# A change to a kernel

A Trainium2 kernel in raw Bass. Each change is traced through the code before it is run; then its result is given, and at the end why.

## The inputs

From the reference program:

~~~python
D_MODEL = 1024
BATCH = 1
SEQ = 256
DEPTH = 2
D_MIX = D_MODEL
SB_HEAD_DIM = 64
SB_HEADS = (D_MIX // 2) // SB_HEAD_DIM
SB_WIDTH = SB_HEADS * SB_HEAD_DIM
SB_BLOCK = 128
GLA_HEADS = 4
GLA_DV = (D_MIX // 2) // GLA_HEADS
GLA_DK = GLA_DV // 2
GLA_K_WIDTH = GLA_HEADS * GLA_DK
GLA_V_WIDTH = GLA_HEADS * GLA_DV
GLA_RANK = 16
GLA_GATE_NORM = 16.0
GLA_CHUNK = 64
D_IN_PROJ = 3 * SB_WIDTH + 2 * GLA_K_WIDTH + 2 * GLA_V_WIDTH + GLA_RANK
N_GROUPS = 4
EXPERTS_PER_GROUP = 8
TOP_K_IN_GROUP = 2
D_EXPERT = 256
N_MOD = 6
EPS = 1e-6
GRID_W = 64
ROPE_THETA = 10000.0
NEG_INF = -1e30
Q_BLOCK = 128
MLA_HEADS = 4
MLA_Q_RANK = 192
MLA_KV_RANK = 128
MLA_NOPE_DIM = 64
MLA_ROPE_DIM = 32
MLA_V_DIM = 64
DIFF_HEADS = 4
DIFF_QK_DIM = 32
DIFF_V_DIM = 64
SWA_Q_HEADS = 4
SWA_KV_HEADS = 2
SWA_GROUP = SWA_Q_HEADS // SWA_KV_HEADS
SWA_HEAD_DIM = 64
WINDOW = 128
SWA_BLOCK = 128
NA_HEADS = 4
NA_HEAD_DIM = 64
NA_ROWS_MAX = 8
NA_COLS = 16
D_FF = 4 * D_MODEL
def setup_inputs(seed=0):
    out = dict(first_inputs(seed))
    for name, value in second_inputs(seed + 1).items():
        if name != "x":
            out[name + "_2"] = value
    return out
def setup_inputs(seed=0):
    import zlib
    import numpy as np
    out = dict(_drawn_inputs(seed))
    spreads = {}
    factors = {'norm_mix': 2.989,
     'b_gk': 2.969,
     'q_gain': 8.0,
     'k_gain': 5.098,
     'gla_gain': 5.491,
     'b_router_grp': 24.198,
     'b_router_exp': 17.467,
     'mla_q_norm_g_2': 13.916,
     'diff_lambda_k1_2': 2.923,
     'diff_lambda_q2_2': 4.029,
     'diff_lambda_k2_2': 8.0,
     'diff_subln_g_2': 8.728,
     'swa_sinks_2': 8.0,
     'norm_ffn': 5.751,
     'mla_kv_norm_g_2': 3.412,
     'na_rpb_2': 4.207,
     'out_g_mla_2': 6.679,
     'out_g_swa_2': 5.666,
     'out_g_na_2': 6.193,
     'norm2_g_2': 3.384}
    for name, (base, spread) in spreads.items():
        noise = np.random.default_rng([zlib.crc32(name.encode()), seed]).standard_normal(out[name].shape)
        drawn = base * np.exp(spread * noise) if base else spread * noise
        out[name] = __import__('jax').numpy.asarray(drawn.astype(out[name].dtype))
    for name, factor in factors.items():
        out[name] = (out[name] * factor).astype(out[name].dtype)
    return out
~~~

## The kernel

This version passes the check below. Parts that the changes do not touch are left out, as marked.

~~~python
import math
from contextlib import ExitStack
import numpy as np
import concourse.bass as bass
from concourse import mybir
F32 = mybir.dt.float32
F32R = mybir.dt.float32r
U32 = mybir.dt.uint32
ALU = mybir.AluOpType
ACT = mybir.ActivationFunctionType
AX = mybir.AxisListType
EPS = 1e-6
NEG = -1e30
RING = 4
SPLIT = 3
CH = 2048
def layout(parts):
    at, n = {}, 0
    for name, w in parts:
        at[name] = (n, w)
        n += w
    return at, n
CONSTS = [("ident", 128), ("tri", 128), ("neg1", 128), ("mneg", 128), ("keep", 128), ("glam", 128),
          ("swa", 512), ("nam", 64), ("cos32", 32), ("sin32", 32), ("cos64", 64), ("sin64", 64),
          ("reset", 256), ("iota8", 8), ("ones", 128), ("stri", 128), ("slot", 128)]
# ... lines 26 to 32 stand in the diff
C_AT, C_N = layout(CONSTS)
P_AT, P_N = layout(PARAMS)
class Eng:
    def __init__(self, sem):
        self.sem, self.n, self.items = sem, 0, []
    def op(self, fn, *waits, inc=True, chain=True):
        w = [t for t in waits if t is not None]
        if chain and self.n:
            w.append((self.sem, self.n))
        if inc:
            self.n += 1
        self.items.append((w, fn, self.sem if inc else None, 1))
        return (self.sem, self.n)
    def dma(self, fn, sem, value, *waits):
        self.items.append(([t for t in waits if t is not None], fn, sem, 16))
        return (sem, value)
    def begin(self, sem):
        self.outer = (self.items, self.n, self.sem)
        self.items, self.n, self.sem = [], 0, sem
    def end(self, flag, wait, at=None):
        body = self.items
        self.items, self.n, self.sem = self.outer
# ... lines 55 to 59 left out
    def now(self):
        return (self.sem, self.n) if self.n else None
    def replay(self, eng, items=None):
        seen = {}
        for waits, fn, sem, by in self.items if items is None else items:
            if waits == "if":
                flag, wait, body = fn, sem, by
                eng.wait_ge(*wait)
                seen[wait[0]] = max(seen.get(wait[0], 0), wait[1])
# ... lines 69 to 79 left out
            if sem is not None:
                ins.then_inc(sem, by)
def program(nc, a, out, plan):
    ctx = ExitStack()
    with ctx:
        base = (nc.sbuf_base + 63) // 64 * 64
        top = [base]
        ctx.enter_context(nc.sbuf_tensor("fence", [128, (nc.sbuf_usable_end - base) // 4 - 32], F32))
        def sb(name, shape, dt=F32, at=None):
            if at is None:
                at = top[0]
                top[0] += (int(np.prod(shape[1:])) * 4 + 31) // 32 * 32
                assert top[0] <= nc.sbuf_usable_end
            return nc.alloc_sbuf_tensor_at(name, shape, dt, offset=at)
        def sem(name):
            return ctx.enter_context(nc.semaphore(name))
        ring = sb("ring", [128, RING, CH])
# ... lines 97 to 111 stand in the diff
        A_N = (nc.sbuf_usable_end - top[0]) // 128 * 32
        ur = sb("ur", [128, U_N], F32R, at=top[0])
        ar = sb("ar", [128, A_N], F32, at=top[0])
        hT = tuple(hh[:, q, :].rearrange("p (k n) -> p k n", k=8) for q in range(2))
        ps = ctx.enter_context(nc.psum_tensor("ps", [128, 8, 512], F32))
        PE, DV, AC, PO, SP = (Eng(sem(f"e_{n}")) for n in ("pe", "dve", "act", "pool", "sp"))
        ENG = (PE, DV, AC, PO)
        def C(name):
            o, w = C_AT[name]
            return cst[:, o:o + w]
        def PR(name, rows=128):
# ... lines 123 to 132 stand in the diff
                return v.rearrange("p (a b c) -> p a b c", b=dims[1], c=dims[2])
            if len(dims) == 4:
                return v.rearrange("p (a b c d) -> p a b c d", b=dims[1], c=dims[2], d=dims[3])
            return v
        def bc(ap, axis, n):
            v = ap.unsqueeze(axis)
            shape = list(v.shape)
            shape[axis] = n
            return v.to_broadcast(shape)
        def V(name, *args, w=(), **kw):
            return DV.op(lambda e: getter(e, name)(*args, **kw), *w)
# ... lines 144 to 147 left out
            "copy": lambda e: e.tensor_copy, "tt": lambda e: e.tensor_tensor, "ts": lambda e: e.tensor_scalar,
            "stt": lambda e: e.scalar_tensor_tensor, "red": lambda e: e.tensor_reduce,
            "scan": lambda e: e.tensor_tensor_scan, "recip": lambda e: e.reciprocal, "memset": lambda e: e.memset,
            "cpred": lambda e: e.copy_predicated, "max": lambda e: e.max, "maxidx": lambda e: e.max_index,
        })
        def G(name, *args, w=(), **kw):
            return PO.op(lambda e: getter(e, name)(*args, **kw), *w)
        def A(out_, in_, func, w=(), **kw):
            return AC.op(lambda e: e.activation(out_, in_, func, **kw), *w)
        def acopy(out_, in_, w=()):
            return AC.op(lambda e: e.activation(out_, in_, ACT.Copy), *w)
        def mm(out_, pairs, w=()):
            t, n = None, len(pairs)
            for i, (l, r) in enumerate(pairs):
                t = PE.op(lambda e, l=l, r=r, i=i: e.matmul(out_, l, r, start=(i == 0), stop=(i == n - 1)),
                          *(w if i == 0 else ()), inc=(i == n - 1), chain=False)
            return t
        def mm1(out_, l, r, start, stop, w=(), inc=False):
            return PE.op(lambda e: e.matmul(out_, l, r, start=start, stop=stop, skip_group_check=True), *w,
                         inc=inc, chain=False)
        def parts3(l, r):
            return [(l[0], r[0]), (l[0], r[1]), (l[1], r[0])]
        def tr(out_, in_, w=(), inc=True):
# ... lines 171 to 181 stand in the diff
                for i in range(b, b + n):
                    self.freed[i] = None
                return b, w
            def put(self, b, n, *tokens):
                for i in range(b, b + n):
                    self.freed[i] = [t for t in tokens if t is not None]
        pb = Banks()
        class Stream:
            def __init__(self):
# ... lines 191 to 196 stand in the diff
                size = int(np.prod(dims))
                tile = ring[0:parts, slot, 0:size]
                self.plan.append((tile, dims, split, parts, size))
                self.raw_free.append(None)
                v = tile.rearrange("p (a b) -> p a b", b=dims[1]) if len(dims) == 2 else tile
                waits = [lambda: self.raw_free[n - RING]] if n >= RING else []
                self.toks.append(SP.dma(lambda e: e.dma_start(v, src), self.sems[slot], 16 * (n // RING + 1), *waits))
            def prepare(self):
                while self.ready < len(self.plan) and self.ready < self.at + SPLIT:
                    n = self.ready
                    tile, dims, split, parts, size = self.plan[n]
# ... lines 208 to 213 stand in the diff
                        self.n_spl += 1
                        self.spl_of[n] = s
                        hi, lo = spl[0:parts, s, 0, 0:size], spl[0:parts, s, 1, 0:size]
                        t = AC.op(lambda e, hi=hi, tile=tile: e.activation(hi, tile, ACT.Copy), self.toks[n], *self.spl_free[s], chain=False)
# ... lines 218 to 224 left out
            def next(self):
                n = self.at
                self.at += 1
                self.prepare()
                return (*self.tiles[n], n)
            def free(self, n, tok):
# ... lines 231 to 235 left out
        W = Stream()
        def barrier():
            toks = [e.now() for e in ENG]
            for e in ENG:
# ... lines 240 to 245 stand in the diff
            nonlocal n_ld
            n_ld += 16
            SP.dma(lambda e: e.dma_start(dst, src), s_ld, n_ld, *waits)
# ... lines 249 to 256 left out
        def rstd(dst, ss, dim, w=()):
            n = dst.shape[-1]
            G("ts", dst, ss, 1.0 / dim, EPS, ALU.mult, ALU.add, w=w)
            return G("tt", dst, dst, mh[:, 0:n], ALU.pow)
        def norm(w=()):
            t = None
            for i in range(2):
                t = A(xn[:, i, :], x[:, i, :], ACT.Square, accum_out=st[:, i:i + 1], w=w)
            t = rstd(st[:, 2:4], st[:, 0:2], 1024, w=[t])
            for i in range(2):
                t = V("ts", xn[:, i, :], x[:, i, :], st[:, 2 + i:3 + i], None, ALU.mult, w=[t])
            return t
        def norm_T(stage, gain, shift=None):
            return to_T(xn, stage, gain, shift, [norm()])
# ... lines 271 to 273 left out
        def to_T(src, stage, gain, shift, w, split=True):
            toks = []
            for k2 in range(4):
                b, bw = pb.get()
                for kk in range(2):
                    for i in range(2):
                        t = tr(ps[:, b, kk * 256 + i * 128:kk * 256 + i * 128 + 128],
                               src[:, i, 2 * k2 + kk::8], w=[*w, *bw])
                for kk in range(2):
                    k = 2 * k2 + kk
                    u = A(stage[:, k, :], ps[:, b, kk * 256:kk * 256 + 256], ACT.Identity, scale=gain[:, k:k + 1],
                          **({} if shift is None else {"bias": shift[:, k:k + 1]}), w=[t])
                pb.put(b, 1, u)
                if split:
                    ks = slice(2 * k2, 2 * k2 + 2)
                    u = V("copy", hT[0][:, ks, :], stage[:, ks, :], w=[u])
                    u = V("tt", hT[1][:, ks, :], stage[:, ks, :], hT[0][:, ks, :], ALU.subtract)
                toks.append(u)
            return toks[-1:]
# ... lines 293 to 310 left out
        def colsT(cn, w, bank=None):
# ... lines 312 to 314 left out
            for half in range(2):
                tile, tok, n = W.next()
                for m in range(cn // 128):
                    for k in range(4):
                        kk = 4 * half + k
                        pr = parts3([v[:, k, m * 128:(m + 1) * 128] for v in tile], [v[:, kk, :] for v in hT])
# ... lines 321 to 324 left out
                W.free(n, t)
            return b, t
        cc = PR("c")
        t = A(cact[:, 0:8], cc, ACT.Exp, scale=-1.0)
# ... lines 329 to 374 stand in the diff
                return V("tt", xs, xs, p, ALU.add, w=[t])
            tmp = xn[:, i, c * 512:(c + 1) * 512]
            t1 = V("tt", tmp, p, gate[:, g, c * 512:(c + 1) * 512], ALU.mult, w=[t])
            V("tt", xs, xs, tmp, ALU.add)
            return t1
        def cols_plan(wap, c0, cn):
            for half in range(2):
                W.add(rows(wap, c0, cn, 4 * half, 4), 4, cn)
        def out_proj(mix, stage, gain, w, g=None):
            tt = to_T(mix, stage, gain, None, w)
            for c in range(2):
# ... lines 386 to 394 stand in the diff
            barrier()
            proj = carve(0, 2, 2560)
            gqT = carve(5120, 2, 256)
            gkT = carve(5632, 2, 256)
# ... lines 399 to 405 stand in the diff
            P = []
            for c in range(3):
                P += cols(512, th, sink(c))
            b, tm = colsT(512, th)
            t1 = acopy(gqT, ps[:, b, :].rearrange("p (a b) -> p a b", b=256), w=[tm])
            t2 = V("copy", gkT, ps[:, b + 1, :].rearrange("p (a b) -> p a b", b=256), w=[tm])
            pb.put(b, 2, t1, t2)
            for c in range(3, 5):
                P += cols(512, th, sink(c))
            tile, tok, n = W.next()
            b, bw = pb.get()
            tm = mm(ps[0:16, b, 0:256], [(tile[:, k, :], stage[:, k, :]) for k in range(8)], w=[tok, *th, *bw])
# ... lines 418 to 587 stand in the diff
        def moe_plan(l):
            wg, wu, wd = (a[k][l].rearrange("g e a b -> (g e) a b") for k in ("w_gate", "w_up", "w_down"))
            for e in range(33):
                if e < 32:
                    W.add(wg[e].rearrange("(p k) f -> p k f", k=8), 8, 256)
# ... lines 593 to 603 left out
        def rest(l, flag_tok, pos, ew):
            barrier()
            waits = [e.now() for e in ENG]
            order = (PE, DV, AC, PO, SP)
            for e, n in zip(order, ("pe", "dve", "act", "pool", "sp")):
                e.begin(sem(f"r{l}_{n}"))
            s_w = [sem(f"r{l}_w{q}") for q in range(3)]
# ... lines 611 to 670 left out
        def moe(l):
            barrier()
# ... lines 673 to 774 left out
            barrier()
# ... lines 776 to 785 left out
            for e in range(33):
                q, g = e % 2, e // 8
                if e < 32:
# ... lines 789 to 799 left out
                    h_done[q] = gu_free[q] = DV.op(
                        lambda eng, q=q, g=g, e=e: eng.scalar_tensor_tensor(
# ... lines 802 to 840 left out
            barrier()
        s_na = sem("s_na")
# ... lines 843 to 852 left out
        def mix2(l):
            barrier()
# ... lines 855 to 1074 left out
            barrier()
            out_proj(mix, stage, PR(f"m2g{l}"), [t])
            barrier()
# ... lines 1078 to 1085 left out
        def mlp(l):
            barrier()
# ... lines 1088 to 1090 left out
            barrier()
            up_free, u_free, u_done, st_free = [None] * 2, [None] * 3, [None] * 3, [None] * 2
            for c in range(9):
# ... lines 1094 to 1103 left out
                if c:
                    d = c - 1
                    uv = [v.rearrange("p (f n) -> p f n", f=4) for v in uT[d % 3]]
                    for f2 in range(2):
                        tile, tok, n = W.next()
                        for i in range(2):
                            for cc in range(2):
                                for f in range(2):
                                    pr = parts3([v[:, 2 * f2 + f, i * 128:(i + 1) * 128] for v in uv],
                                                [v[:, f, cc * 512:(cc + 1) * 512] for v in tile])
                                    for q, (l_, r_) in enumerate(pr):
                                        first = d == 0 and f2 == 0 and f == 0 and q == 0
                                        last = d == 7 and f2 == 1 and f == 1 and q == 2
                                        tm = mm1(ps[:, 2 * i + cc, :], l_, r_, first, last, w=[tok, u_done[d % 3]],
                                                 inc=(f == 1 and q == 2))
# ... lines 1119 to 1123 left out
            barrier()
        s_out = sem("s_out")
        def final(normed):
            barrier()
            t = DV.now()
            if normed:
# ... lines 1130 to 1134 left out
                for i in range(2):
                    t = V("stt", xn[:, i, :], x[:, i, :], st[:, 2 + i:3 + i], fin, ALU.mult, ALU.mult, w=[t, (s_ld, n_ld)])
            src = xn if normed else x
            tok = SP.dma(lambda e: e.dma_start(out.rearrange("b (i p) d -> p (b i) d", p=128), src[:, :, :]), s_out, 16, t)
# ... lines 1139 to 1145 stand in the diff
            elif what == "mix2":
                mix2_plan(l)
            elif what == "mlp":
# ... lines 1149 to 1155 stand in the diff
            elif what == "mix2":
                mix2(l)
            elif what == "mlp":
# ... lines 1159 to 1162 left out
        def _(eng):
            SP.replay(eng)
        @block.tensor
        def _(eng):
            PE.replay(eng)
        @block.vector
        def _(eng):
            DV.replay(eng)
        @block.scalar
        def _(eng):
            AC.replay(eng)
        @block.gpsimd
        def _(eng):
# ... lines 1176 to 1189 left out
    lo = np.clip(qc - 8, 0, 48)
# ... lines 1191 to 1203 left out
def params(a):
# ... lines 1205 to 1212 left out
    for l in range(2):
        z[f"nm{l}"], z[f"nf{l}"] = pk(a["norm_mix"][l]), pk(a["norm_ffn"][l])
        z[f"bgk{l}"] = a["b_gk"][l].reshape(2, 128).T
        z[f"qg{l}"] = np.tile(a["q_gain"][l], 2).reshape(128, 1)
        z[f"kg{l}"] = np.tile(a["k_gain"][l], 2).reshape(128, 1)
# ... lines 1218 to 1223 stand in the diff
        z[f"mkv{l}"] = a["mla_kv_norm_g_2"][l].reshape(128, 1)
        z[f"m2g{l}"] = pk(np.concatenate([a["out_g_mla_2"][l], np.tile(a["diff_subln_g_2"][l], 4), a["out_g_swa_2"][l],
                                          a["out_g_na_2"][l]]))
# ... lines 1227 to 1251 left out
~~~

## The check

Each version is built for the chip and then run in the instruction-level simulator with its race detector on. The run must end, and the outputs must be finite and agree with the reference within bounds. A version can fail by a data race, a semaphore race, a deadlock, NaN or inf, wrong values, a read of memory that it has not written, or a refusal by the build. The simulator fills memory that was never written with NaN and refuses most reads of bytes that still belong to an earlier tile.

## Change 1, to the kernel above

~~~diff
--- before.py
+++ after.py
@@ -26,7 +26,7 @@
 PARAMS = [("c", 8)]
 for _l in range(2):
     PARAMS += [(f"nm{_l}", 8), (f"nf{_l}", 8), (f"bgk{_l}", 2), (f"qg{_l}", 1), (f"kg{_l}", 1), (f"mg{_l}", 8),
-               (f"rb{_l}", 36), (f"rw{_l}", 288), (f"gk2{_l}", 256)]
+               (f"rb{_l}", 36), (f"rw{_l}", 288), (f"gk2{_l}", 256), (f"bm{_l}", 48)]
 for _l in range(2):
     PARAMS += [(f"n1{_l}", 8), (f"n2{_l}", 8), (f"mq{_l}", 2), (f"mkv{_l}", 1), (f"m2g{_l}", 8), (f"sink{_l}", 4),
                (f"lam{_l}", 128)]
@@ -97,15 +97,17 @@
         x = sb("x", [128, 2, 1024])
         xn = sb("xn", [128, 2, 1024])
         hh = sb("hh", [128, 2, 2048], F32R)
+        hw = sb("hw", [128, 4096], at=top[0] - 4096 * 4)
         spl = sb("spl", [128, SPLIT, 2, CH], F32R)
+        sw = sb("sw", [128, SPLIT * 2 * CH], at=top[0] - SPLIT * 2 * CH * 4)
         cst = sb("cst", [128, C_N])
         prm = sb("prm", [128, P_N])
         gate = sb("gate", [128, 2, 1024])
         modc = sb("modc", [128, 6, 8])
-        bcol = sb("bcol", [128, 48])
         aff = sb("aff", [128, 4, 8])
-        st = sb("st", [128, 256])
+        st = sb("st", [128, 416])
         cact = sb("cact", [128, 24])
+        ccol = sb("ccol", [128, 8, 32])
         ixt = sb("ixt", [128, 2, 8], U32)
         flags = sb("flags", [128, 2, 2], mybir.dt.int32)
         U_N = 9216
@@ -123,10 +125,10 @@
             o, w = P_AT[name]
             return prm[0:rows, o:o + w]
         ident = C("ident")
-        def carve(off, *dims):
+        def carve(off, *dims, of=ar):
             n = int(np.prod(dims))
-            assert off + n <= A_N, (off, n, A_N)
-            v = ar[:, off:off + n]
+            assert off + n <= of.shape[1], (off, n, of.shape)
+            v = of[:, off:off + n]
             if len(dims) == 2:
                 return v.rearrange("p (a b) -> p a b", b=dims[1])
             if len(dims) == 3:
@@ -171,11 +173,11 @@
             k = in_.shape[0]
             return PE.op(lambda e: e.transpose(out_, in_, ident[0:k, 0:k]), *w, inc=inc, chain=False)
         class Banks:
-            def __init__(self):
-                self.at, self.freed = 0, [[] for _ in range(8)]
-            def get(self, n=1, lo=0, hi=8):
-                if self.at < lo or self.at + n > hi:
-                    self.at = lo
+            def __init__(self, lo=0, hi=8):
+                self.lo, self.hi, self.at, self.freed = lo, hi, lo, [[] for _ in range(8)]
+            def get(self, n=1):
+                if self.at + n > self.hi:
+                    self.at = self.lo
                 b = self.at
                 self.at += n
                 w = [t for i in range(b, b + n) for t in self.freed[i]]
@@ -191,6 +193,7 @@
                 self.sems = [sem(f"w{i}") for i in range(RING)]
                 self.plan, self.raw_free, self.toks, self.tiles = [], [], [], []
                 self.at = self.ready = 0
+                self.hold = False
                 self.spl_free, self.n_spl, self.spl_of = [()] * SPLIT, 0, {}
             def add(self, src, *dims, parts=128, split=True):
                 n, slot = len(self.plan), len(self.plan) % RING
@@ -208,6 +211,8 @@
                     def shaped(v):
                         return v.rearrange("p (a b) -> p a b", b=dims[1]) if len(dims) == 2 else v
                     if split:
+                        if self.hold:
+                            return
                         s = self.n_spl % SPLIT
                         if self.spl_free[s] is None:
                             return
@@ -240,6 +245,25 @@
                 e.items.append(([t for t in toks if t is not None], None, None, 0))
             pb.freed = [[] for _ in range(8)]
             pb.at = 0
+        def merge(*gens):
+            live = list(gens)
+            while live:
+                for g in list(live):
+                    try:
+                        next(g)
+                    except StopIteration:
+                        live.remove(g)
+                yield
+        def lanes(*gens):
+            toks = [PE.now(), AC.now(), DV.now()]
+            for e in ENG:
+                e.items.append((toks, None, None, 0))
+            W.hold = True
+            for _ in merge(*gens):
+                pass
+            barrier()
+            W.hold = False
+            W.prepare()
         s_ld = sem("s_ld")
         n_ld = 0
         def load(dst, src, *waits):
@@ -329,46 +353,56 @@
         V("ts", cact[:, 8:16], cact[:, 0:8], 1.0, None, ALU.add, w=[t])
         V("recip", cact[:, 8:16], cact[:, 8:16])
         CACT = V("tt", cact[:, 16:24], cact[:, 8:16], cc, ALU.mult)
-        s_mod = sem("s_mod")
-        n_mod = [0]
-        def ada_plan(l):
-            for c in range(12):
+        V("memset", ccol[:, :, :], 0.0)
+        CACT = V("copy", ccol[:, :, 0:1], cact[:, 16:24].unsqueeze(2))
+        s_mod = [sem(f"s_mod{q}") for q in range(2)]
+        s_gb = sem("s_gb")
+        mod_n, mod_tok = [0, 0], [None, None]
+        def ada_plan(l, blocks):
+            for c in blocks:
                 for half in range(2):
                     W.add(rows(a["w_ada"][l], c * 512, 512, 4 * half, 4), 4, 512, split=False)
-        def ada(l):
-            barrier()
-            mrow = ar[0:1, 0:6144]
-            brow = ar[0:1, 6144:12288]
-            n_mod[0] += 16
-            tb = AC.dma(lambda e: e.dma_start(brow, a["b_ada"][l:l + 1, :]), s_mod, n_mod[0])
-            for c in range(12):
-                b, bw = pb.get()
+        def gate_bias(l):
+            w = DV.now()
+            for g, s in ((0, 2), (1, 5)):
+                t = AC.dma(lambda e, g=g, s=s: e.dma_start(
+                    gate[:, g, :], a["b_ada"][l, s * 1024:(s + 1) * 1024].partition_broadcast(128)),
+                    s_gb, 32 * l + 16 * g + 16, w)
+            return (s_gb, 32 * l + 32)
+        def ada(l, blocks, bank, tb=None):
+            ev = carve(A_N - 1024, 2, 512)
+            free = None
+            for c in blocks:
+                q, (s, h) = c % 2, divmod(c, 2)
                 for half in range(2):
                     tile, tok, n = W.next()
                     for k in range(4):
-                        kk = 4 * half + k
-                        t = mm1(ps[0:1, b, :], cact[:, 16 + kk:17 + kk], tile[:, k, :], kk == 0, kk == 7,
-                                w=[tok, CACT, *bw], inc=(k == 3))
+                        t = mm1(ps[32 * k:32 * k + 32, bank, :], ccol[:, 4 * half + k, :], tile[:, k, :], half == 0, half == 1,
+                                w=[tok, CACT, free], inc=(k == 3))
                     W.free(n, t)
-                cs = slice(c * 512, c * 512 + 512)
-                t = V("tt", mrow[:, cs], ps[0:1, b, :], brow[:, cs], ALU.add, w=[t, tb])
-                pb.put(b, 1, t)
-            for s in range(6):
-                n_mod[0] += 16
-                td = AC.dma(lambda e, s=s: e.dma_start(
-                    modc[:, s, :], mrow[:, s * 1024:(s + 1) * 1024].rearrange("o (p k) -> o p k", k=8)),
-                    s_mod, n_mod[0], t)
-            for g, s in ((0, 2), (1, 5)):
-                for h in range(2):
-                    b, bw = pb.get()
-                    tm = mm(ps[:, b, :], [(C("ones")[0:1, :], mrow[:, s * 1024 + h * 512:s * 1024 + h * 512 + 512])],
-                            w=[t, *bw])
-                    pb.put(b, 1, acopy(gate[:, g, h * 512:(h + 1) * 512], ps[:, b, :], w=[tm]))
-            V("stt", aff[:, 0, :], modc[:, 1, :], 1.0, PR(f"nm{l}"), ALU.add, ALU.mult, w=[td])
-            V("copy", aff[:, 1, :], modc[:, 0, :])
-            V("stt", aff[:, 2, :], modc[:, 4, :], 1.0, PR(f"nf{l}"), ALU.add, ALU.mult)
-            V("copy", aff[:, 3, :], modc[:, 3, :])
-            barrier()
+                    yield
+                t = acopy(ev[:, q, :], ps[:, bank, :], w=[t, mod_tok[q]])
+                yield
+                t = mm(ps[:, bank, :], [(C("ones"), ev[:, q, :])], w=[t])
+                yield
+                if s in (2, 5):
+                    gs = gate[:, s // 3, h * 512:h * 512 + 512]
+                    free = V("tt", gs, gs, ps[:, bank, :], ALU.add, w=[t, tb])
+                    continue
+                free = acopy(ev[0:1, q, :], ps[0:1, bank, :], w=[t])
+                mod_n[q] += 16
+                mod_tok[q] = AC.dma(lambda e, s=s, h=h, q=q: e.dma_start(
+                    modc[64 * h:64 * h + 64, s, :], ev[0:1, q, :].rearrange("o (p k) -> o p k", k=8)),
+                    s_mod[q], mod_n[q], free)
+                yield
+                if h:
+                    bm = PR(f"bm{l}")[:, 8 * s:8 * s + 8]
+                    d = {0: 1, 1: 0, 3: 3, 4: 2}[s]
+                    if d % 2:
+                        V("tt", aff[:, d, :], modc[:, s, :], bm, ALU.add, w=mod_tok)
+                    else:
+                        V("tt", modc[:, s, :], modc[:, s, :], bm, ALU.add, w=mod_tok)
+                        V("stt", aff[:, d, :], modc[:, s, :], 1.0, PR(f"nf{l}" if d else f"nm{l}"), ALU.add, ALU.mult)
         def residual(c, i, p, t, g=None):
             xs = x[:, i, c * 512:(c + 1) * 512]
             if g is None:
@@ -386,9 +420,14 @@
                 cols(512, tt, lambda i, p, t, c=c: residual(c, i, p, t, g))
         def mix1_plan(l):
             win = a["w_in"][l]
+            if l == 0:
+                ada_plan(0, range(4))
             for c in (0, 512, 1024, 1536, 2048, 2560):
                 cols_plan(win, c, 512)
             W.add(rows(win, 3072, 16, 0, 8), 8, 16, split=False)
+            ada_plan(l, range(4, 12))
+            if l == 0:
+                ada_plan(1, range(4))
             for c in range(2):
                 cols_plan(a["w_out"][l], c * 512, 512)
         def mix1(l):
@@ -399,7 +438,12 @@
             mix = xn
             qkT = carve(6400, 8, 256)
             stage = carve(8448, 8, 256)
-            th = norm_T(stage, aff[:, 0, :], aff[:, 1, :])
+            tn = norm()
+            tb = gate_bias(l)
+            if l == 0:
+                for _ in merge(*(ada(0, (q, q + 2), q) for q in range(2))):
+                    pass
+            th = to_T(xn, stage, aff[:, 0, :], aff[:, 1, :], [tn, DV.now()])
             def sink(c):
                 return lambda i, p, t: (acopy if i else lambda o, s, w: V("copy", o, s, w=w))(
                     proj[:, i, c * 512:(c + 1) * 512], p, w=[t])
@@ -418,170 +462,201 @@
             W.free(n, tm)
             lrT = carve(6144, 256)[0:16, :]
             t_lr = acopy(lrT, ps[0:16, b, 0:256], w=[tm])
-            pb.put(b, 1, t_lr)
-            sq = carve(10496, 2, 1024)
-            t = V("tt", sq, proj[:, :, 0:1024], proj[:, :, 0:1024], ALU.mult, w=P)
-            t = V("red", st[:, 0:32], sq.rearrange("p i (h d) -> p (i h) d", d=64), AX.X, ALU.add)
-            t = rstd(st[:, 32:64], st[:, 0:32], 64, w=[t])
-            for i in range(2):
-                t = V("tt", xn[:, i, :].rearrange("p (h d) -> p h d", d=64),
-                      proj[:, i, 0:1024].rearrange("p (h d) -> p h d", d=64),
-                      bc(st[:, 32 + 16 * i:48 + 16 * i], 2, 64), ALU.mult, w=[t])
-            tq = []
-            for c in range(4):
-                b, bw = pb.get()
-                for m in range(2):
-                    for i in range(2):
-                        tm = tr(ps[:, b, m * 256 + i * 128:m * 256 + i * 128 + 128],
-                                xn[:, i, (2 * c + m) * 128:(2 * c + m + 1) * 128], w=[t, *bw])
-                o = qkT[:, 2 * c:2 * c + 2, :]
-                s = ps[:, b, :].rearrange("p (a b) -> p a b", b=256)
-                if c < 2:
-                    tv = V("ts", o, s, PR(f"qg{l}"), 0.125, ALU.mult, ALU.mult, w=[tm])
-                else:
-                    tv = V("ts", o, s, PR(f"kg{l}"), None, ALU.mult, w=[tm])
-                pb.put(b, 1, tv)
-                tq.append(tv)
-            S = 8448
-            ab, ex, sp, wt = (carve(S + 1536 * q, 4, 384) for q in range(4))
-            for g in range(2):
-                def qh(h):
-                    return slice((h % 2) * 64, (h % 2) * 64 + 64), h // 2
-                def scores(b, j, h, w):
-                    pr, ct = qh(h)
-                    kk, qq = qkT[pr, 4 + ct, :], qkT[pr, ct, :]
-                    return ((ps[:, b + j, 0:256], kk[:, 0:128], qq), (ps[:, b + j, 256:384], kk[:, 128:256], qq[:, 128:256]))
-                b, bw = pb.get(4)
-                for j in range(4):
-                    for o, ll, rr in scores(b, j, 4 * g + j, None):
-                        tm = mm(o, [(ll, rr)], w=[*tq, *bw])
-                z = ps[:, b:b + 4, 0:384]
-                t = A(ab, z, ACT.Abs, w=[tm])
-                t = A(ex, ab, ACT.Exp, scale=-1.0, w=[t])
-                t = A(ab, ex, ACT.Ln, bias=1.0)
-                for j in range(4):
-                    t = V("stt", sp[:, j, :], z[:, j, :], 0.0, ab[:, j, :], ALU.max, ALU.add, w=[t])
-                pb.put(b, 4, t)
-                for o in (0, 256):
-                    t = V("tt", sp[:, :, o:o + 128], sp[:, :, o:o + 128], bc(C("keep"), 1, 4), ALU.mult)
-                b, bw = pb.get(4)
-                for j in range(4):
-                    (o0, l0, r0), (o1, l1, r1) = scores(b, j, 4 * g + j, None)
-                    mm1(o0, l0, r0, True, False, w=[t, *bw])
-                    mm1(o0, C("tri"), sp[:, j, 0:256], False, False)
-                    mm1(o0[:, 128:256], C("neg1"), sp[:, j, 256:384], False, False)
-                    mm1(o0[:, 0:128], ident, C("mneg"), False, True)
-                    mm1(o1, l1, r1, True, False)
-                    mm1(o1, C("tri"), sp[:, j, 256:384], False, False)
-                    tm = mm1(o1, ident, C("mneg"), False, True, inc=True)
-                t = A(wt, ps[:, b:b + 4, 0:384], ACT.Exp, w=[tm])
-                pb.put(b, 4, t)
-                b, bw = pb.get()
-                for j in range(4):
-                    vc = slice(1024 + (4 * g + j) * 64, 1024 + (4 * g + j) * 64 + 64)
-                    mm(ps[:, b, j * 64:j * 64 + 64], [(wt[:, j, 0:128], proj[:, 0, vc])], w=[t, *P, *bw])
-                    tm = mm(ps[:, b, 256 + j * 64:256 + j * 64 + 64],
-                            [(wt[:, j, 128:256], proj[:, 0, vc]), (wt[:, j, 256:384], proj[:, 1, vc])])
-                t = V("copy", mix[:, :, g * 256:(g + 1) * 256], ps[:, b, :].rearrange("p (a b) -> p a b", b=256), w=[tm])
-                pb.put(b, 1, t)
-            barrier()
-            u, lg, bb, eb, enb, ekd, qd, ki, kd = (carve(6400 + 512 * q, 512) for q in range(9))
-            qde, qdo, kdt = (carve(6400 + 512 * (9 + q), 2, 256) for q in range(3))
-            state = carve(12544, 2, 4, 128)
-            sm = carve(13568, 8, 128)
-            V("memset", qde, 0.0)
-            V("memset", qdo, 0.0)
-            V("memset", sm, 0.0)
-            b, bw = pb.get()
-            for f in range(2):
-                tm = mm(ps[:, b, f * 256:f * 256 + 256], [(PR(f"gk2{l}", 16)[:, f * 128:(f + 1) * 128], lrT)], w=[t_lr, *bw])
-            for f in range(2):
-                t = V("ts", u[:, f * 256:f * 256 + 256], ps[:, b, f * 256:f * 256 + 256], PR(f"bgk{l}")[:, f:f + 1], None,
-                      ALU.add, w=[tm])
-            pb.put(b, 1, t)
-            t = A(bb, u, ACT.Abs, w=[t])
-            t = A(eb, bb, ACT.Exp, scale=-1.0, w=[t])
-            t = A(enb, eb, ACT.Ln, bias=1.0)
-            t = V("stt", lg, u, 0.0, enb, ALU.min, ALU.subtract, w=[t])
-            for f in range(2):
-                t = V("scan", bb[:, f * 256:f * 256 + 256], C("reset"), lg[:, f * 256:f * 256 + 256], 0.0, ALU.mult, ALU.add)
-            A(eb, bb, ACT.Exp, scale=1 / 16, w=[t])
-            t1 = A(enb, bb, ACT.Exp, scale=-1 / 16)
-            b4 = bb.rearrange("p (c s) -> p c s", s=64)
-            t = V("tt", u.rearrange("p (c s) -> p c s", s=64), b4[:, :, 63:64].to_broadcast([128, 8, 64]), b4, ALU.subtract)
-            t2 = A(ekd, u, ACT.Exp, scale=1 / 16, w=[t])
-            gq = gqT.rearrange("p a b -> p (a b)")
-            gk = gkT.rearrange("p a b -> p (a b)")
-            V("stt", qd, gq, 0.125, eb, ALU.mult, ALU.mult, w=[t1])
-            V("tt", ki, gk, enb, ALU.mult)
-            t = V("tt", kd, gk, ekd, ALU.mult, w=[t2])
-            qd4 = qd.rearrange("p (f c e s) -> p f c e s", f=2, c=2, e=2)
-            for e, dst in ((0, qde), (1, qdo)):
-                tqd = V("copy", dst.rearrange("p f (c e s) -> p f c e s", c=2, e=2)[:, :, :, e, :], qd4[:, :, :, e, :])
-            b, bw = pb.get()
-            for i in range(2):
+            def stick():
+                bk = Banks(0, 4)
+                sq = carve(10496, 2, 1024)
+                t = V("tt", sq, proj[:, :, 0:1024], proj[:, :, 0:1024], ALU.mult)
+                t = V("red", st[:, 0:32], sq.rearrange("p i (h d) -> p (i h) d", d=64), AX.X, ALU.add)
+                t = rstd(st[:, 32:64], st[:, 0:32], 64, w=[t])
+                yield
+                for i in range(2):
+                    t = V("tt", xn[:, i, :].rearrange("p (h d) -> p h d", d=64),
+                          proj[:, i, 0:1024].rearrange("p (h d) -> p h d", d=64),
+                          bc(st[:, 32 + 16 * i:48 + 16 * i], 2, 64), ALU.mult, w=[t])
+                yield
+                tq = []
+                for c in (0, 2, 1, 3):
+                    b, bw = bk.get()
+                    for m in range(2):
+                        for i in range(2):
+                            tm = tr(ps[:, b, m * 256 + i * 128:m * 256 + i * 128 + 128],
+                                    xn[:, i, (2 * c + m) * 128:(2 * c + m + 1) * 128], w=[t, *bw])
+                    o = qkT[:, 2 * c:2 * c + 2, :]
+                    s = ps[:, b, :].rearrange("p (a b) -> p a b", b=256)
+                    if c < 2:
+                        tv = V("ts", o, s, PR(f"qg{l}"), 0.125, ALU.mult, ALU.mult, w=[tm])
+                    else:
+                        tv = V("ts", o, s, PR(f"kg{l}"), None, ALU.mult, w=[tm])
+                    bk.put(b, 1, tv)
+                    tq.append(tv)
+                    yield
+                yield from merge(*(heads(q, tq) for q in range(2)))
+            def heads(lane, tq):
+                b = 2 * lane
+                ab, sp = (carve(8448 + 1536 * lane + 768 * q, 2, 384) for q in range(2))
+                free = None
+                for g in (lane, lane + 2):
+                    def scores(j):
+                        pr, ct = slice(64 * j, 64 * j + 64), g
+                        kk, qq = qkT[pr, 4 + ct, :], qkT[pr, ct, :]
+                        return ((ps[:, b + j, 0:256], kk[:, 0:128], qq), (ps[:, b + j, 256:384], kk[:, 128:256], qq[:, 128:256]))
+                    for j in range(2):
+                        for o, ll, rr in scores(j):
+                            tm = mm(o, [(ll, rr)], w=[*tq, free])
+                    yield
+                    z = ps[:, b:b + 2, 0:384]
+                    t = A(ab, z, ACT.Abs, w=[tm])
+                    t = A(ab, ab, ACT.Exp, scale=-1.0)
+                    yield
+                    t = A(ab, ab, ACT.Ln, bias=1.0)
+                    yield
+                    t = V("stt", sp, z, 0.0, ab, ALU.max, ALU.add, w=[t])
+                    s3 = sp.rearrange("p j (c n) -> p j c n", n=128)[:, :, 0::2, :]
+                    t = V("tt", s3, s3, bc(bc(C("keep"), 1, 2), 1, 2), ALU.mult)
+                    yield
+                    for j in range(2):
+                        (o0, l0, r0), (o1, l1, r1) = scores(j)
+                        mm1(o0, l0, r0, True, False, w=[t])
+                        mm1(o0, C("tri"), sp[:, j, 0:256], False, False)
+                        mm1(o0[:, 128:256], C("neg1"), sp[:, j, 256:384], False, False)
+                        mm1(o0[:, 0:128], ident, C("mneg"), False, True)
+                        mm1(o1, l1, r1, True, False)
+                        mm1(o1, C("tri"), sp[:, j, 256:384], False, False)
+                        tm = mm1(o1, ident, C("mneg"), False, True, inc=True)
+                    yield
+                    t = A(ab, z, ACT.Exp, w=[tm])
+                    yield
+                    for j in range(2):
+                        vc = slice(1024 + (2 * g + j) * 64, 1024 + (2 * g + j) * 64 + 64)
+                        mm(ps[:, b, j * 64:j * 64 + 64], [(ab[:, j, 0:128], proj[:, 0, vc])], w=[t])
+                        tm = mm(ps[:, b, 128 + j * 64:128 + j * 64 + 64],
+                                [(ab[:, j, 128:256], proj[:, 0, vc]), (ab[:, j, 256:384], proj[:, 1, vc])])
+                    yield
+                    free = V("copy", mix[:, :, g * 128:(g + 1) * 128],
+                             ps[:, b, 0:256].rearrange("p (a b) -> p a b", b=128), w=[tm])
+                    yield
+            def gla():
+                bk = Banks(4, 7)
+                u, lg, bb, eb, enb, ekd, qd, ki, kd = (carve(512 * q, 512, of=sw) for q in range(9))
+                qde, qdo, kdt = (carve(512 * (9 + q), 2, 256, of=sw) for q in range(3))
+                state = carve(6144, 2, 4, 128, of=sw)
+                sm = carve(7168, 8, 128, of=sw)
+                o, sg, s2 = (carve(8192 + 1024 * q, 2, 512, of=sw) for q in range(3))
+                G("memset", qde, 0.0)
+                G("memset", qdo, 0.0)
+                tz = G("memset", sm, 0.0)
+                b, bw = bk.get()
                 for f in range(2):
-                    tm = tr(ps[:, b, i * 256 + f * 128:i * 256 + f * 128 + 128],
-                            kd[:, f * 256 + i * 128:f * 256 + i * 128 + 128], w=[t, *bw])
-            tk = acopy(kdt, ps[:, b, :].rearrange("p (a b) -> p a b", b=256), w=[tm])
-            pb.put(b, 1, tk)
-            b, bw = pb.get(3)
-            for c in range(3):
-                pr = slice((c % 2) * 64, (c % 2) * 64 + 64)
+                    tm = mm(ps[:, b, f * 256:f * 256 + 256], [(PR(f"gk2{l}", 16)[:, f * 128:(f + 1) * 128], lrT)], w=[t_lr, *bw])
+                yield
                 for f in range(2):
-                    tm = mm(ps[:, b + c, f * 256:f * 256 + 256],
-                            [(kdt[pr, c // 2, f * 128:(f + 1) * 128], proj[pr, c // 2, 1536 + f * 256:1536 + f * 256 + 256])],
-                            w=[tk, *bw])
-            for c in range(3):
+                    t = V("ts", u[:, f * 256:f * 256 + 256], ps[:, b, f * 256:f * 256 + 256], PR(f"bgk{l}")[:, f:f + 1], None,
+                          ALU.add, w=[tm])
+                bk.put(b, 1, t)
+                yield
+                t = A(bb, u, ACT.Abs, w=[t])
+                t = A(eb, bb, ACT.Exp, scale=-1.0)
+                tg = A(sg, proj[:, :, 2048:2560], ACT.Exp, scale=-1.0)
+                t = A(enb, eb, ACT.Ln, bias=1.0)
+                yield
+                t = V("stt", lg, u, 0.0, enb, ALU.min, ALU.subtract, w=[t])
                 for f in range(2):
-                    for hh in range(2):
-                        pr = slice(hh * 64, hh * 64 + 64)
-                        o = state[pr, f, c + 1, :]
-                        kv = ps[pr, b + c, f * 256 + hh * 128:f * 256 + hh * 128 + 128]
-                        if c == 0:
-                            ts = V("copy", o, kv, w=[tm])
-                        else:
-                            ts = V("stt", o, state[pr, f, c, :], eb[pr, f * 256 + c * 64 + 63:f * 256 + c * 64 + 64], kv,
-                                   ALU.mult, ALU.add, w=[tm])
-            pb.put(b, 3, ts)
-            b, bw = pb.get(2)
-            for i in range(2):
-                for h in range(4):
-                    pr, f = slice((h % 2) * 64, (h % 2) * 64 + 64), h // 2
-                    cs = slice(f * 256 + i * 128, f * 256 + i * 128 + 128)
-                    tm = mm(ps[:, b + h % 2, i * 256 + f * 128:i * 256 + f * 128 + 128], [(ki[pr, cs], qd[pr, cs])], w=[tqd, *bw])
-            gm = bc(C("glam"), 1, 4).bitcast(U32)
-            for i in range(2):
-                t = V("cpred", sm[:, 4 * i:4 * i + 4, :], gm, ps[:, b + i, :].rearrange("p (a b) -> p a b", b=128), w=[tm])
-            pb.put(b, 2, t)
-            b, bw = pb.get(4)
-            for i in range(2):
-                for h in range(4):
-                    pr, f = slice((h % 2) * 64, (h % 2) * 64 + 64), h // 2
-                    cs = slice(i * 128, i * 128 + 128)
-                    pairs = [(sm[:, 4 * (h % 2) + 2 * i + f, :], proj[:, i, 1536 + h * 128:1536 + h * 128 + 128])]
-                    if i:
-                        pairs.append((qde[pr, f, cs], state[pr, f, 2, :]))
-                    pairs.append((qdo[pr, f, cs], state[pr, f, 2 * i + 1, :]))
-                    tm = mm(ps[:, b + 2 * i + h % 2, f * 128:f * 128 + 128], pairs, w=[t, ts, *bw])
-            o = carve(14592, 2, 512)
-            sg = carve(15616, 2, 512)
-            s2 = carve(16640, 2, 512)
-            for i in range(2):
-                t = V("copy", o[:, i, :].rearrange("p (f e d) -> p e f d", f=2, e=2),
-                      ps[:, b + 2 * i:b + 2 * i + 2, 0:256].rearrange("p e (f d) -> p e f d", d=128), w=[tm])
-            pb.put(b, 4, t)
-            V("tt", s2, o, o, ALU.mult)
-            t = V("red", st[:, 0:8], s2.rearrange("p i (h d) -> p (i h) d", d=128), AX.X, ALU.add)
-            t1 = rstd(st[:, 8:16], st[:, 0:8], 128, w=[t])
-            t = A(sg, proj[:, :, 2048:2560], ACT.Exp, scale=-1.0)
-            V("ts", sg, sg, 1.0, None, ALU.add, w=[t])
-            V("recip", sg, sg)
-            V("tt", sg, sg, proj[:, :, 2048:2560], ALU.mult)
-            V("tt", o.rearrange("p i (h d) -> p (i h) d", d=128), o.rearrange("p i (h d) -> p (i h) d", d=128),
-              bc(st[:, 8:16], 2, 128), ALU.mult, w=[t1])
-            t = V("tt", mix[:, :, 512:1024], o, sg, ALU.mult)
-            barrier()
+                    t = V("scan", bb[:, f * 256:f * 256 + 256], C("reset"), lg[:, f * 256:f * 256 + 256], 0.0, ALU.mult, ALU.add)
+                yield
+                A(eb, bb, ACT.Exp, scale=1 / 16, w=[t])
+                t1 = A(enb, bb, ACT.Exp, scale=-1 / 16)
+                b4 = bb.rearrange("p (c s) -> p c s", s=64)
+                t = V("tt", u.rearrange("p (c s) -> p c s", s=64), b4[:, :, 63:64].to_broadcast([128, 8, 64]), b4, ALU.subtract)
+                yield
+                t2 = A(ekd, u, ACT.Exp, scale=1 / 16, w=[t])
+                gq = gqT.rearrange("p a b -> p (a b)")
+                gk = gkT.rearrange("p a b -> p (a b)")
+                V("stt", qd, gq, 0.125, eb, ALU.mult, ALU.mult, w=[t1])
+                V("tt", ki, gk, enb, ALU.mult)
+                yield
+                t = V("tt", kd, gk, ekd, ALU.mult, w=[t2])
+                qd4 = qd.rearrange("p (f c e s) -> p f c e s", f=2, c=2, e=2)
+                for e, dst in ((0, qde), (1, qdo)):
+                    tqd = V("copy", dst.rearrange("p f (c e s) -> p f c e s", c=2, e=2)[:, :, :, e, :], qd4[:, :, :, e, :], w=[tz])
+                yield
+                b, bw = bk.get()
+                for i in range(2):
+                    for f in range(2):
+                        tm = tr(ps[:, b, i * 256 + f * 128:i * 256 + f * 128 + 128],
+                                kd[:, f * 256 + i * 128:f * 256 + i * 128 + 128], w=[t, *bw])
+                yield
+                tk = acopy(kdt, ps[:, b, :].rearrange("p (a b) -> p a b", b=256), w=[tm])
+                bk.put(b, 1, tk)
+                yield
+                for c in range(3):
+                    pr = slice((c % 2) * 64, (c % 2) * 64 + 64)
+                    b, bw = bk.get()
+                    for f in range(2):
+                        tm = mm(ps[:, b, f * 256:f * 256 + 256],
+                                [(kdt[pr, c // 2, f * 128:(f + 1) * 128], proj[pr, c // 2, 1536 + f * 256:1536 + f * 256 + 256])],
+                                w=[tk, *bw])
+                    yield
+                    for f in range(2):
+                        for hh in range(2):
+                            pr = slice(hh * 64, hh * 64 + 64)
+                            so = state[pr, f, c + 1, :]
+                            kv = ps[pr, b, f * 256 + hh * 128:f * 256 + hh * 128 + 128]
+                            if c == 0:
+                                ts = V("copy", so, kv, w=[tm])
+                            else:
+                                ts = V("stt", so, state[pr, f, c, :], eb[pr, f * 256 + c * 64 + 63:f * 256 + c * 64 + 64], kv,
+                                       ALU.mult, ALU.add, w=[tm])
+                    bk.put(b, 1, ts)
+                    if c == 0:
+                        V("ts", sg, sg, 1.0, None, ALU.add, w=[tg])
+                        V("recip", sg, sg)
+                        V("tt", sg, sg, proj[:, :, 2048:2560], ALU.mult)
+                yield
+                b, bw = bk.get(2)
+                for i in range(2):
+                    for h in range(4):
+                        pr, f = slice((h % 2) * 64, (h % 2) * 64 + 64), h // 2
+                        cs = slice(f * 256 + i * 128, f * 256 + i * 128 + 128)
+                        tm = mm(ps[:, b + h % 2, i * 256 + f * 128:i * 256 + f * 128 + 128], [(ki[pr, cs], qd[pr, cs])],
+                                w=[tqd, *bw])
+                yield
+                gm = bc(C("glam"), 1, 4).bitcast(U32)
+                for i in range(2):
+                    t = V("cpred", sm[:, 4 * i:4 * i + 4, :], gm, ps[:, b + i, :].rearrange("p (a b) -> p a b", b=128), w=[tm])
+                bk.put(b, 2, t)
+                yield
+                for i in range(2):
+                    b, bw = bk.get(2)
+                    for h in range(4):
+                        pr, f = slice((h % 2) * 64, (h % 2) * 64 + 64), h // 2
+                        cs = slice(i * 128, i * 128 + 128)
+                        pairs = [(sm[:, 4 * (h % 2) + 2 * i + f, :], proj[:, i, 1536 + h * 128:1536 + h * 128 + 128])]
+                        if i:
+                            pairs.append((qde[pr, f, cs], state[pr, f, 2, :]))
+                        pairs.append((qdo[pr, f, cs], state[pr, f, 2 * i + 1, :]))
+                        tm = mm(ps[:, b + h % 2, f * 128:f * 128 + 128], pairs, w=[t, ts, *bw])
+                    yield
+                    t = V("copy", o[:, i, :].rearrange("p (f e d) -> p e f d", f=2, e=2),
+                          ps[:, b:b + 2, 0:256].rearrange("p e (f d) -> p e f d", d=128), w=[tm])
+                    bk.put(b, 2, t)
+                    yield
+                V("tt", s2, o, o, ALU.mult)
+                t = V("red", st[:, 64:72], s2.rearrange("p i (h d) -> p (i h) d", d=128), AX.X, ALU.add)
+                t1 = rstd(st[:, 72:80], st[:, 64:72], 128, w=[t])
+                yield
+                V("tt", o.rearrange("p i (h d) -> p (i h) d", d=128), o.rearrange("p i (h d) -> p (i h) d", d=128),
+                  bc(st[:, 72:80], 2, 128), ALU.mult, w=[t1])
+                V("tt", sg, o, sg, ALU.mult)
+                gla_out.append(sg)
+            gla_out = []
+            more = [ada(l, range(4, 12), 7, tb)]
+            if l == 0:
+                more.append(ada(1, range(4), 7))
+            def chained(gens):
+                for g in gens:
+                    yield from g
+            lanes(stick(), gla(), chained(more))
+            t = V("copy", mix[:, :, 512:1024], gla_out[0])
             out_proj(mix, carve(6400, 8, 256), PR(f"mg{l}"), [t], 0)
             barrier()
         over_at = []
@@ -1139,7 +1214,6 @@
             SP.items.append(([tok], None, None, 0))
         for what, l in plan:
             if what == "mix1":
-                ada_plan(l)
                 mix1_plan(l)
             elif what == "moe":
                 moe_plan(l)
@@ -1149,7 +1223,6 @@
                 mlp_plan(l)
         for what, l in plan:
             if what == "mix1":
-                ada(l)
                 mix1(l)
             elif what == "moe":
                 moe(l)
@@ -1218,6 +1291,7 @@
         z[f"mg{l}"] = pk(np.concatenate([one, np.tile(a["gla_gain"][l], 4)]))
         z[f"rb{l}"] = row(np.concatenate([a["b_router_grp"][l], a["b_router_exp"][l]]))
         z[f"rw{l}"] = np.concatenate([a["w_router_grp"][l], a["w_router_exp"][l]], 1).reshape(128, 288)
+        z[f"bm{l}"] = a["b_ada"][l].reshape(6, 128, 8).transpose(1, 0, 2).reshape(128, 48)
         z[f"gk2{l}"] = np.concatenate([a["w_gk2"][l], np.zeros((112, 256), np.float32)], 0)
         z[f"n1{l}"], z[f"n2{l}"] = pk(a["norm1_g_2"][l]), pk(a["norm2_g_2"][l])
         z[f"mq{l}"] = np.concatenate([a["mla_q_norm_g_2"][l], pad]).reshape(2, 128).T
~~~

### Trace

1. The diff, hunk by hunk.
- `PARAMS` gains `bm{l}` of 48 columns, filled in `params`.
- `hw` is laid over `hh`, and `sw` over `spl`. `bcol` goes, `st` grows to 416, `ccol` [128,8,32] is new.
- `carve` takes `of=`. `Banks` takes its range at construction.
- `Stream.hold` stops `prepare` at a split tile. `merge` and `lanes` interleave generators at build time.
- `ada` is now a generator over blocks, using `ccol`, 32-partition PSUM outputs, `ev`, `s_mod[q]`, `s_gb`, `gate`, `modc` and `aff`.
- `mix1_plan` plans the ada blocks: 0..3 first for layer 0, and 4..11 (then layer 1's 0..3) after the 3072 tile.
- `mix1` runs two ada generators through `merge`, then `lanes(stick(), gla(), chained(more))` on banks 0-3, 4-6 and 7.
- The copy of `gla_out[0]` into `mix` follows `lanes`.

2. Aliases and parameters. `spl` has 3*2*2048 = 12288 words per partition, 49152 bytes, a multiple of 32, so `at=top[0] - SPLIT * 2 * CH * 4` is exactly its start. `hh` is 4096 words, so `hw` aligns too. `b_ada.reshape(6,128,8).transpose(1,0,2)` puts element s*1024+8p+k at [p, 8s+k]. The DMA puts half h, 512 values, on partitions 64h..64h+63, eight each. The two agree.

3. Are the ada matmuls legal? Outputs start at partitions 0, 32, 64 and 96, with 32 stationary columns and 512 moving columns, one bank. The first trip (half 0) uses start=True in four different quadrants. The Trainium skill's PSUM page says a first matmul clears bits only over its bank and the quadrants it writes, so k=1 does not clear k=0. Half 1 adds. Only column 0 of `ccol` is nonzero, so rows 0, 32, 64 and 96 hold partial sums, the others 0. The `ones` matmul over `ev` sums them onto every partition. This closes.

4. Is `gate` ordered? Both bias DMAs share `s_gb`, but the wait is for the total 32l+32, not an intermediate value, and `V("tt", gs, gs, ps..., w=[t, tb])` carries it. The DMA itself waits on `DV.now()`. For `modc`, each q has its own semaphore, and the next write of `ev[:, q]` waits on `mod_tok[q]`. This closes.

5. Does each ada generator receive the weight tile it means to use? The plan is `for c in blocks: for half in range(2): W.add(...)`, so layer 0 queues tile 0 = (c0,h0), 1 = (c0,h1), 2 = (c1,h0), 3 = (c1,h1), 4 = (c2,h0), and so on. `W.next()` hands out `self.tiles[self.at]` in that order, with no key for block or half.

6. The consumers are `merge(*(ada(0, (q, q + 2), q) for q in range(2)))`. In `ada` the `yield` after `W.free(n, t)` is inside the half loop. `merge` calls `next` on generator 0, then on generator 1. By hand:
- round 1: generator 0 (c=0, half=0) takes tile 0, correct. Generator 1 (c=1, half=0) takes tile 1, which holds block 0, half 1.
- round 2: generator 0 (c=0, half=1) takes tile 2, which is block 1, half 0. Generator 1 (c=1, half=1) takes tile 3, correct.
- the same exchange happens for blocks 2 and 3: (c3,h0) takes tile 5 = (c2,h1), and (c2,h1) takes tile 6 = (c3,h0).

7. The effect: output block 0 becomes c[half 0]·W[h0, block 0] + c[half 1]·W[h0, block 1]. Rows of the wrong K half and columns of the wrong block are used. Blocks 0..3 are the shift and scale of the first mix (s=0, 1), written to `aff[:, 1]` and `aff[:, 0]` and used by `to_T`. Everything stays finite, ordered and written, but layer 0's modulation is wrong. This is certain on every schedule, since the exchange is fixed when the program is built. The counts still match (8 tiles planned, 8 taken), so nothing hangs.

8. Is the same exchange present inside `lanes`? There `chained(more)` is the only consumer of `W`, with blocks in order 4..11, then layer 1's 0..3. The plan has the same order. This closes.

9. Entry to `lanes`. At the 3072 tile, `at` becomes 13 and `ready` may reach 16; the tiles after it are unsplit ada tiles, so no new split lands in `spl`. All engines wait on PE, ACT and DVE tokens before `sw` is written. `W.hold` then stops at the first w_out tile. This closes.

10. Exit from `lanes`: `barrier()`, `W.hold = False`, `W.prepare()`, and only then `V("copy", mix[:, :, 512:1024], gla_out[0])`. `gla_out[0]` is `sg`, at `sw` words 9216..10239. `prepare` now fills three split slots, each size 4*512 = 2048 words. Slot 2's `hi` is words 8192..10239, all of `sg`. Its ACT write waits for the load, the slot's free tokens and the barrier, not for the later DVE copy.

11. What kind of fault is that? The producer of `lo`, after the ACT write of `hi`, stands in left-out lines. If it is on DVE, the chained copy comes after a subtraction that read slot 2's `hi`, so it finds weights in place of the gated output. If it is on another engine, the ACT write and the DVE read are unordered, a data race. The printed lines do not decide this.

12. The attention lanes. Lane 0 uses banks 0-1 and lane 1 banks 2-3, after all of `tq`, and `ab` is rewritten only through chained ACT ops or tokens. Lane 1's `ab`/`sp` start at 9984 and overlap `sq` (10496..12543), which DVE finished before `tq`. `mix` is `xn`, written only after its transposes. GLA cycles banks 4-6 with freed tokens, and `tz` is taken by the DVE copies before `cpred`. These close.

13. Weighing. Step 7 is certain and needs no left-out line: layer 0's shift and scale come from swapped weight tiles. Step 10 is certain as an overwrite hazard, but whether it is a race depends on an unseen engine. If it is a race, the detector would speak before the comparison. The forecast is finite wrong values, with a data race as the second possibility.

Verdict before the run: it gives wrong values (chance of passing: 2 in 100).

### Result

The version failed with a data race.

~~~text
PsumBankConflict: PSUM bank conflict (core 0): DVE READ(ps) and the earlier PE WRITE(ps) both use PSUM bank 7, partitions 0-31, and nothing orders them: the earlier instruction is PE instruction #621 and engine DVE is only synchronized with PE instructions through #620.
Prior Instruction I-1713 :  PE Matmult wait:S[w1]>=160 out=[dt.float32@ps_set+3584:[[4096, 32], [1, 512]]] in=[dt.float32@ring_49_set+2048:[[8192, 128], [1, 512]], dt.float32@ccol_63_set:[[256, 128], [1, 32]]] start_tensor_calc=True stop_tensor_calc=False tile_size=(128, 32) tile_position=(0, 0) 
Current Instruction I-11618 : DVE TensorTensor wait:S[e_dve]>=96 out=[dt.float32@gate_58_set+1536:[[2048, 128], [1, 512]]] in=[dt.float32@gate_58_set+1536:[[2048, 128], [1, 512]], dt.float32@ps_set+3584:[[4096, 128], [1, 512]]] op=AluOpType.add  update:S[e_dve]++1
~~~

## Trying a fix

The message names a DVE add into `gate` at offset 1536, block c=11, reading PSUM bank 7, against PE #621, a matmul into bank 7 waiting only for `S[w1]>=160`. Counting the plan, 8 + 12 + 1 + 16 tiles precede tile 37, slot 1, value 16*(9+1)=160: block 0 of `ada(1, range(4), 7)`. Its `free = None` forgets the last reader left by `ada(l, range(4, 12), 7, tb)`, so the new matmul overwrites the bank unordered. `chained` set this off. The repair must give the first matmul the earlier reader's token; the body starts lazily, so `DV.now()` there covers that add. Two printed faults remain behind it. The plan must follow the tile order that step 6 counts. As step 10 found, `W.prepare()` may overwrite `sg` before its copy; leaving it to `W.next()` after `to_T` orders it.

~~~diff
--- before.py
+++ after.py
@@ -264,5 +264,4 @@
             barrier()
             W.hold = False
-            W.prepare()
         s_ld = sem("s_ld")
         n_ld = 0
@@ -372,5 +371,5 @@
         def ada(l, blocks, bank, tb=None):
             ev = carve(A_N - 1024, 2, 512)
-            free = None
+            free = DV.now()
             for c in blocks:
                 q, (s, h) = c % 2, divmod(c, 2)
@@ -422,5 +421,8 @@
             win = a["w_in"][l]
             if l == 0:
-                ada_plan(0, range(4))
+                for q in (0, 2):
+                    for half in range(2):
+                        for c in (q, q + 1):
+                            W.add(rows(a["w_ada"][0], c * 512, 512, 4 * half, 4), 4, 512, split=False)
             for c in (0, 512, 1024, 1536, 2048, 2560):
                 cols_plan(win, c, 512)
~~~

The second generator's matmul now waits for the block 11 add. Only tokens already emitted are waited for, so no cycle arises. The first eight tiles keep their count and match the two merged consumers. The ACT write of `spl` slot 2 now follows the transposes' readers, which wait for the copy of `sg`. The risk is a left-out line of the stream that relies on the early `prepare`, or another fault in the large diff; both seem less likely than a pass. Chance of passing: 80 in 100.

The patched version passed the check.

The run confirms only that the three edits together pass; neither the plan order nor the dropped `W.prepare()` was tested alone, and the patched version was not run on a chip. The patch cures the race. The second generator starts in the same `next` call that emits the block 11 add, so there `DV.now()` is exactly that add's token. At the other starts of `ada` it adds order that the banks do not need, behind the DVE work of `norm` or the first DVE operations of `stick`. A last-reader token kept per bank would avoid that. Preparing the w_out tiles before the late copy is given up.

## Why change 1 failed

The deciding rule is in the message: two engines used one bank and the same partitions, and nothing ordered them. The Trainium skill's PSUM page also demands a guard per bank and quadrant. Before the change, `pb.get()` handed each bank's freed tokens to its next user, and `ada` stood between barriers. A chip could be harmed too: overlapping accesses raise `PSUM_COLLISION` and corrupt reads, and an early `start=True` matmul overwrites the sum that DVE needs.

The trace in hindsight. Step 8's answer on tile order is right, but it was the only step that looked at `chained(more)`, and it did not ask how bank 7 passes from one generator to the next. Step 7's statement that everything stays ordered is false for that reason. Step 12 covered banks 0-3 and 4-6 but never bank 7. The unchecked assumption was that consecutive generators on one bank hand over its last reader. `free = None` inside `ada` and the `continue` after the DVE add showed otherwise.

Step 9's count is wrong: in layer 0, after the 3072 tile, `at` is 8+12+1 = 21, not 13. The conclusion survives, since the next tiles are unsplit.

Steps 5 to 7 named a second fault that the code bears out, the swapped tiles. The race was reported before any value comparison, so no run showed its effect; the patched version plans the tiles in the order in which they are taken. Step 10's overwrite of `sg` is also real by the printed order, and the patched version moves `prepare` behind the copy. Step 13 ranked certain wrong values first, although a race stops the run earlier.

To carry over. When generators with local "last reader" tokens are run one after another on the same PSUM bank, check that the first write of the next waits for the last read of the previous, especially on a path that leaves by `continue`.
